# A change to a kernel

A Trainium2 kernel in raw Bass. Each change is traced through the code before it is run; then its result is given, and at the end why.

## The inputs

From the reference program:

~~~python
D_MODEL = 1024
BATCH = 1
SEQ = 512
DEPTH = 2
EPS = 1e-6
MLSTM_HEADS = 4
MLSTM_HEAD_DIM = 128
MLSTM_WIDTH = MLSTM_HEADS * MLSTM_HEAD_DIM
MLSTM_CHUNK = 128
CONV_GROUPS = 4
CONV_CH = D_MODEL // 2
CONV_K = 3
IN0_WIDTH = 4 * MLSTM_WIDTH + 2 * MLSTM_HEADS + 3 * CONV_CH
MIX0_WIDTH = MLSTM_WIDTH + CONV_CH
SB_HEADS = 16
SB_HEAD_DIM = D_MODEL // SB_HEADS
SB_BLOCK = 128
PEER_HEADS = 8
PEER_NKEYS = 128
PEER_EXPERTS = PEER_NKEYS * PEER_NKEYS
PEER_QDIM = 256
PEER_HALF = PEER_QDIM // 2
PEER_TOPK = 16
PEER_TOKEN_BLOCK = 128
kernel_name = "hybrid_mlstm_conv_stickbreak_peer"
_drawn_inputs = setup_inputs
def setup_inputs(seed: int = 0) -> dict:
    key = jax.random.key(seed)
    ks = iter(jax.random.split(key, 40))
    nrm = lambda shape, s: jax.random.normal(next(ks), shape, jnp.float32) * s
    gain = lambda n: 1.0 + 0.02 * jax.random.normal(next(ks), (n,), jnp.float32)
    D = D_MODEL
    inp = {}
    inp["x"] = nrm((BATCH, SEQ, D), 1.0)
    inp["c"] = nrm((BATCH, D), 1.0)
    inp["l0_ada_w"] = nrm((D, 6 * D), 0.2 * D ** -0.5)
    inp["l0_ada_b"] = nrm((6 * D,), 0.01)
    inp["l0_norm_mix"] = gain(D)
    inp["l0_w_in"] = nrm((D, IN0_WIDTH), D ** -0.5)
    inp["l0_b_igate"] = nrm((MLSTM_HEADS,), 0.5)
    inp["l0_b_fgate"] = jnp.linspace(3.0, 6.0, MLSTM_HEADS, dtype=jnp.float32) + nrm((MLSTM_HEADS,), 0.1)
    inp["l0_conv_w"] = nrm((CONV_K, CONV_CH), CONV_K ** -0.5)
    inp["l0_mlstm_norm"] = gain(MLSTM_WIDTH)
    inp["l0_w_out"] = nrm((MIX0_WIDTH, D), MIX0_WIDTH ** -0.5)
    inp["l0_norm_ffn"] = gain(D)
    inp["l0_peer_wq"] = nrm((D, PEER_HEADS * PEER_QDIM), D ** -0.5)
    inp["l0_peer_k1"] = nrm((PEER_NKEYS, PEER_HALF), PEER_HALF ** -0.5)
    inp["l0_peer_k2"] = nrm((PEER_NKEYS, PEER_HALF), PEER_HALF ** -0.5)
    inp["l0_peer_u"] = nrm((PEER_EXPERTS, D), D ** -0.5)
    inp["l0_peer_v"] = nrm((PEER_EXPERTS, D), PEER_HEADS ** -0.5)
    inp["l1_ada_w"] = nrm((D, 6 * D), 0.2 * D ** -0.5)
    inp["l1_ada_b"] = nrm((6 * D,), 0.01)
    inp["l1_norm_mix"] = gain(D)
    inp["l1_w_qkv"] = nrm((D, 3 * D), D ** -0.5)
    inp["l1_q_norm"] = gain(SB_HEAD_DIM)
    inp["l1_k_norm"] = gain(SB_HEAD_DIM)
    inp["l1_w_out"] = nrm((D, D), D ** -0.5)
    inp["l1_norm_ffn"] = gain(D)
    inp["l1_peer_wq"] = nrm((D, PEER_HEADS * PEER_QDIM), D ** -0.5)
    inp["l1_peer_k1"] = nrm((PEER_NKEYS, PEER_HALF), PEER_HALF ** -0.5)
    inp["l1_peer_k2"] = nrm((PEER_NKEYS, PEER_HALF), PEER_HALF ** -0.5)
    inp["l1_peer_u"] = nrm((PEER_EXPERTS, D), D ** -0.5)
    inp["l1_peer_v"] = nrm((PEER_EXPERTS, D), PEER_HEADS ** -0.5)
    return inp
def setup_inputs(seed=0):
    import zlib
    import numpy as np
    out = dict(_drawn_inputs(seed))
    spreads = {}
    factors = {'l0_b_igate': 43.312,
     'l0_mlstm_norm': 2.868,
     'l1_ada_b': 2.75,
     'l1_norm_mix': 3.281,
     'l1_q_norm': 6.577,
     'l1_k_norm': 6.454,
     'l1_norm_ffn': 10.156}
    for name, (base, spread) in spreads.items():
        noise = np.random.default_rng([zlib.crc32(name.encode()), seed]).standard_normal(out[name].shape)
        drawn = base * np.exp(spread * noise) if base else spread * noise
        out[name] = __import__('jax').numpy.asarray(drawn.astype(out[name].dtype))
    for name, factor in factors.items():
        out[name] = (out[name] * factor).astype(out[name].dtype)
    return out
~~~

## The kernel

This version passes the check below. Parts that the changes do not touch are left out, as marked.

~~~python
from contextlib import ExitStack
import concourse.bass as bass
from concourse import mybir
F32 = mybir.dt.float32
F32R = mybir.dt.float32r
BF16 = mybir.dt.bfloat16
U32 = mybir.dt.uint32
ALU = mybir.AluOpType
ACT = mybir.ActivationFunctionType
AX_X = mybir.AxisListType.X
ds = bass.ds
P = 128
SEQ = 512
D = 1024
DC = D // P
EPS = 1e-6
CH = SEQ // P
HEADS = 4
SB_HEADS = 16
HD = D // SB_HEADS
# ... lines 21 to 28 left out
QUAD = 4
FETCHED = P
DENSE_T = SEQ - FETCHED
DENSE_C = DENSE_T // P
PICKS = PH * TOPK
U_ROWS, V_ROWS = 4, 4
# ... lines 35 to 56 left out
def dot_beside(v):
    i, r = divmod(v - 2, V_DOT_EVERY)
    return U_DOTS + i if r == 0 and 0 <= i < PICKS - U_DOTS else None
Z_AT = V_DOT_EVERY * (PICKS - U_DOTS - 1) + 4
assert Z_AT < Z_HALF
# ... lines 62 to 65 left out
MASKED = -1.0e30
HEADS_FROM = 13
ADA_FROM = 6
NO_SIGN = 0x7FFFFFFF
N_IN = 29
N_OUT = DC
# ... lines 72 to 75 left out
OUT0 = IN0 + N_IN
WQ0 = OUT0 + N_OUT
# ... lines 78 to 80 left out
WQ1 = OUT1 + N_OUT
# ... lines 82 to 85 left out
OUTP = (OUT0, OUT1)
RING = 4
LEAD = 3
ADA = 6 * DC
def evacuators():
    dense = "a" * NKEYS + "n" * (NKEYS - DC) + "d" * DC
    layer = "d" * N_OUT + "a" * N_WQ + dense
    return "a" * N_IN + layer + "a" * N_QKV + layer
COUNTS = {"scores": N_WQ, "sc": N_WQ, "ranked": N_WQ, "gate_arg": 1, "gate_exp": 1, "ex": 3, "ex_tp": 3,
          "exT": 5, "hot": QUADS, "one": QUADS, "one_lo": QUADS, "gate_lo": 1, "g_mm": QUADS, "g_hi": QUADS, "g_out": QUADS, "stored0": 16 * PIECES * ((STORED + 1) // 2), "stored1": 16 * PIECES * (STORED // 2), "picked": 2,
          "h_rows": 1, "h_copied": 1, "v_row": 16 * PICKS // V_ROWS, "dotted": PICKS, "z_gel": 2,
          "added": PICKS, "acc": DENSE_C - 1, "y_rows": 2 * DENSE_C, "turned": DC,
          "gel_stored": 16 * (NKEYS // 4 - 1), "unit0": 16 * NKEYS // UNIT - 16, "unit1": 16 * NKEYS // UNIT, "product": NKEYS, "a_hi": NKEYS,
          "acted": NKEYS}
NORMS = ("n0", "f0", "n1", "f1")
NORM_COUNTS = {"sq": DC, "acc": DC, "var": 1, "std": 1, "root": 1, "rstd": 1, "y": DC, "hi": DC, "lo": DC}
BY_VECTOR = {"n0": 0, "f0": DC - 1, "n1": DC // 2, "f1": DC - 1}
SHIFT = {"n0": (0, 0), "f0": (0, 3 * DC), "n1": (1, 0), "f1": (1, 3 * DC)}
def counted(layer):
# ... lines 105 to 116 stand in the diff
def emptied(kind, t):
    return EVAC[:t + 1].count(kind)
def build(nc, stream, x_t, c, ada, ada_b, gains, gate_b, conv_w, mnorm, keys, qk_norm, u0, v0, u1, v1, out_t):
    ctx = ExitStack()
    base = -(-nc.sbuf_base // 64) * 64
    limit = nc.sbuf_usable_end
    place = [base]
    def sb(name, shape, dt=F32):
        size = mybir.dt.size(dt)
        for n in shape[1:]:
            size *= n
        t = nc.alloc_sbuf_tensor_at(name, shape, dt, offset=place[0])
        place[0] += -(-size // 64) * 64
        assert place[0] <= limit, (name, place[0], limit)
        return t
    ident = sb("ident", [P, P])
    identb = sb("identb", [P, P], BF16)
    ones = sb("ones", [P, P])
    mean = sb("mean", [P, 1])
    root_mean = sb("root_mean", [P, CH])
    halfones = sb("halfones", [P, P])
# ... lines 138 to 144 stand in the diff
    gain = sb("gain", [P, 4, DC])
    scol = sb("scol", [P, 4, DC])
    g1p = sb("g1p", [P, 4, DC])
    gateb = sb("gateb", [HEADS, 2])
    convw = sb("convw", [P, HEADS, 3])
    mnormc = sb("mnormc", [P, HEADS])
    qkn = sb("qkn", [P, 2])
    keysT = sb("keysT", [P, 2, 2, NKEYS])
    cvec = sb("cvec", [P, D])
    adacol = sb("adacol", [P, 2])
    grant = sb("grant", [P, 1])
    hot_at = place[0]
    ada_w = sb("ada_w", [P, 2, D])
    raw = sb("raw", [P, RING, D])
    w_hi = sb("w_hi", [P, RING, D], F32R)
    w_lo = sb("w_lo", [P, RING, D], F32R)
    xT = sb("xT", [P, DC, SEQ])
    h_hi_at = place[0]
    h_hi = sb("h_hi", [P, DC, SEQ], F32R)
# ... lines 164 to 169 stand in the diff
    sq = sb("sq", [P, 2, SEQ])
    acc = sb("acc", [P, SEQ])
    hw = sb("hw", [P, DC, SEQ])
    assert place[0] <= limit
    place[0] = arena
    qT = sb("qT", [P, HEADS, SEQ])
    kT = sb("kT", [P, HEADS, SEQ])
    vT = sb("vT", [P, HEADS, SEQ])
    oT = sb("oT", [P, HEADS, SEQ])
    temp_at = place[0]
    cbT = sb("cbT", [P, HEADS, SEQ])
    ccT = sb("ccT", [P, HEADS, SEQ])
    chT = sb("chT", [P, HEADS, SEQ])
    rrow = sb("rrow", [HEADS, CH, P])
    mrow = sb("mrow", [HEADS, CH, P])
    iwrow = sb("iwrow", [HEADS, CH, P])
    emrow = sb("emrow", [HEADS, CH, P])
    wrow = rrow
    v_nat = sb("v_nat", [P, CH, 2 * P])
    k_nat = sb("k_nat", [P, CH - 1, P])
    state = sb("state", [P, CH - 1, 2 * P])
    gcols = sb("gcols", [P, 2, CH, HEADS])
# ... lines 192 to 199 stand in the diff
    li = sb("li", [HEADS, CH, P])
    lf = sb("lf", [HEADS, CH, P])
    t1 = sb("t1", [HEADS, CH, P])
    scanb = sb("scanb", [HEADS, 2, CH, P + P // 2])
    scanm = sb("scanm", [HEADS, 2, CH, P + P // 2])
    assert place[0] <= temp_at + 3 * HEADS * SEQ * 4
    place[0] = arena
    aq = sb("aq", [P, DC, SEQ])
    ak = sb("ak", [P, DC, SEQ])
    av = sb("av", [P, CH, D])
    work_at = place[0]
# ... lines 211 to 215 left out
    assert place[0] <= arena + 64 * KB
    place[0] = work_at
# ... lines 218 to 224 left out
    place[0] = arena
    ada_out = sb("ada_out", [P, ADA_SPARE, D])
    place[0] = arena + 64 * KB
    ada_mid = sb("ada_mid", [P, ADA_SPARE, D])
    place[0] = arena
    sc = sb("sc", [P, N_WQ, CH, NKEYS])
    place[0] = arena
    pick = sb("pick", [P, TOPK, CH * PH, TOPK])
    place[0] = arena + N_WQ * SEQ * 4
# ... lines 234 to 244 left out
    ranked_end = place[0]
    place[0] = arena + N_WQ * SEQ * 4
# ... lines 247 to 249 left out
    place[0] = ranked_end
    assert place[0] <= limit - 4 * SEQ * 4
    place[0] = arena
# ... lines 253 to 258 left out
    place[0] = max(place[0], ranked_end)
# ... lines 260 to 264 left out
    assert place[0] <= limit - 4 * DENSE_T * 4 - (limit % 64)
    place[0] = arena
    y_rows = sb("y_rows", [P, DENSE_C, D])
    place[0] = hot_at
    plane = sb("plane", [P, 2, QUAD, 2, NKEYS], F32R)
    gel_at = limit - 4 * DENSE_T * 4 - (limit % 64)
    place[0] = gel_at
    gel = sb("gel", [P, 4, DENSE_T])
    place[0] = arena
    gates = sb("gates", [P, 2, STORED, UNIT, BATCH])
    gin = sb("gin", [P, 2, UNIT, DENSE_T])
    place[0] = arena + 2 * NKEYS * BATCH * 4
    a_hi = sb("a_hi", [P, A_RING, DENSE_T], F32R)
    a_lo = sb("a_lo", [P, A_RING, DENSE_T], F32R)
    assert place[0] <= ranked_end
    place[0] = h_lo_at
    v_rows = sb("v_rows", [P, V_ROWS, D])
    place[0] = h_hi_at
# ... lines 283 to 289 left out
    misc = [gbank[i // 2][:, 2 * (i % 2):2 * (i % 2) + 2].rearrange("p t n e -> p (t n e)") for i in range(4)]
# ... lines 291 to 297 left out
    def S(name):
        if name not in sems:
            sems[name] = ctx.enter_context(nc.semaphore(name))
        return sems[name]
# ... lines 302 to 316 left out
    def _(sp_):
# ... lines 318 to 350 left out
        for layer in range(2):
# ... lines 352 to 359 left out
            for t in range(DENSE[layer] + FIRST_UNIT_AT + UNIT_LEAD, v0_ + NKEYS):
                u, r = divmod(t - v0_ + 1, UNIT)
# ... lines 362 to 364 left out
            done = v0_ + NKEYS
        sp_.wait_ge(S("out_stored"), 16 * DC)
    @block.gpsimd
    def _(pool):
        def link(ins, n=[0]):
            n[0] += 1
            ins.then_inc(S("pool_link"), 1)
            pool.wait_ge(S("pool_link"), n[0])
        for dst, src in ((adab, ada_b), (gain, gains), (gateb, gate_b), (convw, conv_w), (mnormc, mnorm),
# ... lines 374 to 386 stand in the diff
                               pattern=[[-1, P]], channel_multiplier=1)
        pool.affine_select(out=causal[:], in_=causal[:], compare_op=ALU.is_ge, fill=0.0, base=0,
                           pattern=[[1, P]], channel_multiplier=-1)
        pool.affine_select(out=halfones[:, 0:HD], in_=halfones[:, 0:HD], compare_op=ALU.is_ge, fill=0.0,
                           base=HD - 1, pattern=[[0, HD]], channel_multiplier=-1)
        pool.affine_select(out=halfones[:, HD:], in_=halfones[:, HD:], compare_op=ALU.is_ge, fill=0.0,
                           base=-HD, pattern=[[0, HD]], channel_multiplier=1)
        pool.iota(iota[:], [[1, P]], base=0, channel_multiplier=0,
                  allow_small_or_imprecise_dtypes=True).then_inc(S("const_ready"), 1)
        def low(t, off=0):
            s = t % RING
            pool.wait_ge(split_hi, t + 1 + off)
            pool.tensor_tensor(w_lo[:, s, :], raw[:, s, :], w_hi[:, s, :].bitcast(F32),
                               ALU.subtract).then_inc(split_lo, 1)
        def lows(first, end):
            wait(pool, split_lo, first)
            rounds = (end - first) // RING
            with pool.Fori(0, rounds) as i:
                for t in range(first, first + RING):
                    low(t, i * RING)
            for t in range(first + rounds * RING, end):
                low(t)
# ... lines 409 to 420 left out
        def peer(layer):
# ... lines 422 to 433 left out
            for j in range(PICKS):
                v_fetch(layer, j)
                dotted = dot_beside(j - V_ROWS)
                if dotted is not None and dotted + U_ROWS - 1 < PICKS:
                    u_fetch(layer, dotted + U_ROWS - 1)
        lows(0, DENSE0 + U_EARLY + LOW_AHEAD)
        peer(0)
        lows(DENSE0 + 2 * NKEYS, DENSE1 + U_EARLY + LOW_AHEAD)
        peer(1)
    @block.scalar
    def _(act):
        def high(t, off=0):
            if t >= N_TILES:
                return
            s = t % RING
            act.wait_ge(landed[s], 16 * (t // RING + 1) + off * (16 // RING))
            wait(act, tile_done, t - RING + 1 + off)
            act.activation(w_hi[:, s, :], raw[:, s, :], ACT.Copy).then_inc(split_hi, 1)
        def link(ins, n=[0]):
            n[0] += 1
            ins.then_inc(S("act_link"), 1)
            act.wait_ge(S("act_link"), n[0])
# ... lines 456 to 462 left out
        def ada_load(n):
            b = n % 4
            wait(act, S("ada_used"), n - 3)
            act.dma_start((ada_w, ada_more)[b // 2][:, b % 2, :], ada[2 * DC + n]).then_inc(S(f"ada{b}"), 16)
        def v_ada_load(i):
            act.wait_ge(S("ada_used"), 4 * DC + V_COL + max(i - 1, 0))
            act.dma_start(ada_w[:, i % 2, :], ada[6 * DC + V_COL + i]).then_inc(S(f"ada{i % 2}"), 16)
        def spare_load(tile, col, first, i):
            if i >= ADA_SPARE:
# ... lines 472 to 477 stand in the diff
        act.activation(cvec[:], cvec[:], ACT.Silu).then_inc(S("silu"), 1)
        for k in range(DC):
            square("n0", k, (S("x_landed"), 16))
        def norm(tag):
            l, part = SHIFT[tag]
            act.wait_ge(S("norm_var"), normed(tag, "var") + 1)
            act.activation(root_mean[:], root_mean[:], ACT.Sqrt).then_inc(S("norm_std"), 1)
            for k in range(DC):
                act.wait_ge(S("norm_y"), normed(tag, "y") + k + 1)
                act.activation(h_hi[:, k, :], hw[:, k, :], ACT.Identity, bias=mod[:, l, part + k:part + k + 1]
                               ).then_inc(S("norm_hi"), 1)
        norm("n0")
        ada_load(0)
        ada_load(1)
        def row_log():
            act.wait_ge(S("row_abs"), 1)
            act.preload_act_table_set("natural_log_exp_and_others")
            link(act.activation(t1[:], t1[:], ACT.Exp, scale=-1.0))
            act.activation(t1[:], t1[:], ACT.Ln, bias=1.0).then_inc(S("row_ln"), 1)
        def row_exps():
            act.wait_ge(S("row_m"), 1)
# ... lines 499 to 511 stand in the diff
                               ACT.Copy).then_inc(S("v_nat"), 1)
                act.wait_ge(S("d_arg"), h + 1)
                act.activation(pt[:], pt[:], ACT.Exp, scale=-1.0).then_inc(S("d_exp"), 1)
# ... lines 515 to 520 stand in the diff
                act.wait_ge(S("hm_var"), h + 1)
                act.activation(den_w[:, h, :], den_w[:, h, :], ACT.Sqrt).then_inc(S("hm_std"), 1)
        def conv_high(k):
            act.wait_ge(S("conv"), k + 1)
# ... lines 525 to 531 stand in the diff
                conv_high(0)
            b = bank[t % RING]
            e = emptied_sem["a"]
            which, k = divmod(m - 1, 4)
            if m == 0:
                act.activation(li[:], b[0:HEADS, :].rearrange("p (c n) -> p c n", c=CH), ACT.Copy)
                act.activation(lf[:], b[32:32 + HEADS, :].rearrange("p (c n) -> p c n", c=CH), ACT.Copy
                               ).then_inc(e, 1)
            elif which == 0:
                act.activation(qT[:, k, :], b[:], ACT.Copy, scale=float(P) ** -0.5).then_inc(e, 1)
            elif which == 6:
                act.activation(oT[:, k, :], b[:], ACT.Sigmoid).then_inc(e, 1)
            else:
# ... lines 545 to 550 stand in the diff
                act.wait_ge(S("norm_lo"), normed("n0", "lo") + DC)
            if ADA_FROM - 1 <= m < ADA_FROM + 14:
# ... lines 553 to 565 stand in the diff
        mixed(HEADS - 1)
        def projected_out(layer):
            for m in range(N_OUT):
                t = OUTP[layer] + m
                if m or layer:
                    high(t + LEAD)
                square(f"f{layer}", m, (emptied_sem["d"], emptied("d", t)))
                if m == 0:
                    for i in range(ADA_SPARE):
                        spare_load(ada_out, (0, OUT1_COL)[layer], (0, OUT_DOTS + QKV_DOTS)[layer], i)
# ... lines 576 to 579 left out
        def peer(layer):
            past = counted(layer)
            norm(f"f{layer}")
            def scores_out(m):
                act.wait_ge(S("scores"), past["scores"] + m + 1)
                act.activation(sc[:, m, :, :], misc[m % 2][:].rearrange("p (c n) -> p c n", c=CH),
                               ACT.Copy).then_inc(S("sc"), 1)
            for m in range(N_WQ):
                t = WQ[layer] + m
                high(t + LEAD)
                act.wait_ge(tile_done, t + 1)
                wait(act, S("scores"), past["scores"] + m - 1)
                act.activation(qs[:, m % 2, :], bank[t % RING][:], ACT.Copy
# ... lines 593 to 598 left out
            def u_tile(n, off=0, quads=()):
                t, s = t0 + n, n % 4
                high(t + LEAD, off)
# ... lines 602 to 616 left out
            for n in range(2):
                last = act.activation(h_rows[:, n * SEQ:(n + 1) * SEQ], misc[2 + n][:], ACT.Copy)
# ... lines 619 to 626 left out
            act.activation(ex[:, 2, :, :], ex[:, 2, :, :], ACT.Exp).then_inc(S("gate_exp"), 1)
# ... lines 628 to 630 left out
            for n in range(2):
                act.activation(exT[:, n, :], misc[n][:, 0:DENSE_T], ACT.Copy).then_inc(S("exT"), 1)
            act.activation(gate_hi, misc[2][:, 0:DENSE_T], ACT.Copy).then_inc(S("exT"), 1)
            act.activation(keys_at, iota[:], ACT.Copy).then_inc(S("exT"), 1)
            act.wait_ge(S("exT"), past["exT"] + 3)
            act.activation(high_part, gate_hi.bitcast(F32), ACT.Copy).then_inc(S("exT"), 1)
            def low_planes(q):
# ... lines 638 to 640 left out
                for u in range(QUAD):
                    last = act.activation(plane[:, q % 2, u, 1, :], hot[:, q % 2, 1, u, :].bitcast(F32), ACT.Copy,
                                          scale=gate_lo[:, QUAD * q + u:QUAD * q + u + 1])
                last.then_inc(S("one_lo"), 1)
            def gates_high(q):
# ... lines 646 to 649 left out
                act.activation(stage[:, b % 2, :, o:o + QUAD], gbank[q % 2][:, :, 0].rearrange("p t e -> p e t"),
                               ACT.Copy).then_inc(S("g_hi"), 1)
# ... lines 652 to 656 left out
            def a_high(n, off=0):
                x = gel[:, n % 4, :] if n < KEPT else gin[:, n // UNIT % 2, n % UNIT, :]
                act.wait_ge(S("product"), past["product"] + n + 1 + off)
                act.activation(a_hi[:, n % A_RING, :], x, ACT.Copy).then_inc(S("a_hi"), 1)
# ... lines 661 to 677 left out
            for v in range(NKEYS):
# ... lines 679 to 682 left out
                high(t0 + NKEYS + v + LEAD)
# ... lines 684 to 693 left out
            for c in range(DENSE_C):
                summed(c)
                act.activation(y_rows[:, c, 0:SEQ], sums[c][0][:], ACT.Copy).then_inc(S("y_rows"), 1)
# ... lines 697 to 702 left out
        act.activation(negtri_r[:], negtri[:], ACT.Copy)
        act.activation(negones_r[:], ones[:], ACT.Copy, scale=-1.0).then_inc(S("neg"), 1)
        act.activation(half_r[:], halfones[:], ACT.Copy).then_inc(S("half_r"), 1)
# ... lines 706 to 708 left out
        def v_out(k):
            act.wait_ge(S("av_tp"), k + 1)
            act.activation(av[:, :, k * P:(k + 1) * P], misc[k % 2][:].rearrange("p (c n) -> p c n", c=CH),
                           ACT.Copy).then_inc(S("av_out"), 1)
        for m in range(N_QKV):
            t = QKV1 + m
            high(t + LEAD)
            act.wait_ge(tile_done, t + 1)
            if m < 2 * DC:
# ... lines 718 to 720 left out
                act.activation(qf[:, m % 2, :], bank[t % RING][:], ACT.Copy
                               ).then_inc(emptied_sem["a"], 1)
            else:
# ... lines 724 to 726 left out
                act.activation(qf[:, m % 2, :], bank[t % RING][:], ACT.Copy
# ... lines 728 to 739 left out
        def sticks(h):
            for j in range(CH):
                act.wait_ge(S("z_abs"), CH * h + j + 1)
                zs = sp[:, h % 2, j, j * P:]
                act.activation(zs, zs, ACT.Exp, scale=-1.0).then_inc(S("z_exp"), 1)
                act.wait_ge(S("z_exp"), CH * h + j + 1)
                act.activation(zs, zs, ACT.Ln, bias=1.0).then_inc(S("z_ln"), 1)
        def stick_highs(h):
            wait(act, S("logw"), CH * h)
            for j in range(CH):
                act.wait_ge(S("sp"), CH * h + j + 1)
                act.activation(sp_hi[:, j, j * P:], sp[:, h % 2, j, j * P:], ACT.Copy
                               ).then_inc(S("sp_hi"), 1)
        def weights(h):
            for j in range(CH):
                act.wait_ge(S("logw"), CH * h + together[j])
                wait(act, S("att_out"), h)
                act.activation(att[:, j, j * P:], zq(h, j, j), ACT.Exp).then_inc(S("att"), 1)
        def mixed(h):
            o = HD * (h % 2)
            act.wait_ge(S("att_out"), h + 1)
            act.activation(h_hi[o:o + HD, h // 2, :], obank(h)[o:o + HD, :], ACT.Copy
# ... lines 762 to 779 left out
    def _(pe):
# ... lines 781 to 813 left out
        def v_tile(layer, v):
# ... lines 815 to 822 left out
            for c in range(DENSE_C):
                own = slice(c * P, (c + 1) * P)
                ah, al = a_hi[:, v % A_RING, own], a_lo[:, v % A_RING, own]
                for a, w in ((ah, hi), (al, hi), (ah, lo)):
                    for half in range(2):
                        mm = pe.matmul(sums[c][half][:], a, w[:, half * SEQ:(half + 1) * SEQ],
                                       start=(v == 0 and a is ah and w is hi), stop=(v == NKEYS - 1 and w is lo))
# ... lines 830 to 832 left out
        def turn_sums(layer):
# ... lines 834 to 836 left out
            for k in range(DC):
# ... lines 838 to 840 left out
                for c in range(CH):
                    rows = y_rows[:, c, own] if c < DENSE_C else fetched[:, own]
                    last = pe.transpose(misc[k % 4][:, c * P:(c + 1) * P], rows, ident[:])
                last.then_inc(S("turned"), 1)
        def norm(tag):
# ... lines 846 to 858 left out
            for c in range(CH):
                last = pe.matmul(misc[1][:, c * P:(c + 1) * P], root_mean[:, c:c + 1].to_broadcast([P, P]), ident[:],
                                 start=True, stop=True)
            last.then_inc(S("norm_rstd"), 1)
        def begin(t):
            pe.wait_ge(split_lo, t + 1)
            if t >= RING:
                pe.wait_ge(emptied_sem[EVAC[t - RING]], emptied(EVAC[t - RING], t - RING))
        def highs(t, k, first):
            w = slice(k * P, (k + 1) * P)
            pe.matmul(bank[t % RING][:], w_hi[:, t % RING, w], h_hi[:, k, :], start=first, stop=False)
            pe.matmul(bank[t % RING][:], w_lo[:, t % RING, w], h_hi[:, k, :], start=False, stop=False)
        def lows(t, k, last):
            mm = pe.matmul(bank[t % RING][:], w_hi[:, t % RING, k * P:(k + 1) * P], h_lo[:, k, :], start=False,
                           stop=last)
            if last:
                mm.then_inc(tile_done, 1)
        def first_tiles(tag, t0):
            for t in (t0, t0 + 1):
                begin(t)
                for k in range(DC):
                    if t == t0:
                        pe.wait_ge(S("norm_hi"), normed(tag, "hi") + k + 1)
                    highs(t, k, k == 0)
            for t in (t0, t0 + 1):
                for k in range(DC):
                    if t == t0:
                        pe.wait_ge(S("norm_lo"), normed(tag, "lo") + k + 1)
                    lows(t, k, k == DC - 1)
        def ring_by_rows(t0, ks, by_rows, hi_ready, lo_ready):
            for n, k in enumerate(ks[:by_rows]):
                hi_ready(k)
                for t in range(t0, t0 + RING):
                    if n == 0:
                        begin(t)
                    highs(t, k, n == 0)
                lo_ready(k)
                for t in range(t0, t0 + RING):
                    lows(t, k, False)
            for t in range(t0, t0 + RING):
                for k in ks[by_rows:]:
                    if t == t0:
                        hi_ready(k)
                    highs(t, k, False)
                    if t == t0:
                        lo_ready(k)
                    lows(t, k, k == ks[-1])
        pe.wait_ge(S("const_ready"), 1)
        norm("n0")
        def head_work(h, step):
            if step == 0:
                wait(pe, S("hm_var"), h)
                for k in range(CH - 1):
                    last = pe.transpose(misc[2][:, k * P:(k + 1) * P], kT[:, h, k * P:(k + 1) * P], ident[:])
                last.then_inc(S("k_tp"), 1)
# ... lines 914 to 927 stand in the diff
                for k in range(CH - 1):
                    b = (misc[3], misc[3], misc[0])[k]
                    o = (0, 2 * P, 0)[k]
                    last = pe.matmul(b[:, o:o + 2 * P], k_nat[:, k, :], v_nat[:, k, :], start=True, stop=True)
                last.then_inc(S("state_mm"), 1)
            elif step == 2:
                pe.wait_ge(S("pt"), h + 1)
                pe.wait_ge(S("qw"), h + 1)
                pe.wait_ge(S("state"), h + 1)
                for b, vn, st, done in ((misc[1], lambda k: ones[:], P, "den"),
                                        (misc[2], lambda k: v_nat[:, k, 0:P], 0, "num")):
                    for k in range(CH):
                        c_ = slice(k * P, (k + 1) * P)
                        last = pe.matmul(b[:, c_], vn(k), pt[:, c_], start=True, stop=(k == 0))
                        if k:
# ... lines 943 to 949 stand in the diff
                pe.matmul(misc[3][:], ones[:], qw[:, h, :], start=True, stop=True).then_inc(S("hm_ss"), 1)
        for m in range(N_IN):
            if m == 0:
                ring_by_rows(IN0, [*range(DC)], DC - 2, lambda k: pe.wait_ge(S("norm_hi"), normed("n0", "hi") + k + 1),
                             lambda k: pe.wait_ge(S("norm_lo"), normed("n0", "lo") + k + 1))
            elif m >= RING:
                h_tile(IN0 + m)
            if m == 7:
                pe.wait_ge(S("row_r"), 1)
                for k in range(CH):
                    last = pe.transpose(misc[0][:, k * HEADS:(k + 1) * HEADS], rrow[:, k, :],
                                        ident[0:HEADS, 0:HEADS])
                last.then_inc(S("r_tp"), 1)
# ... lines 963 to 969 stand in the diff
                for k in range(CH):
                    last = pe.transpose(misc[1][:, k * HEADS:(k + 1) * HEADS], wrow[:, k, :],
                                        ident[0:HEADS, 0:HEADS])
# ... lines 973 to 978 stand in the diff
        def mixed_high(k):
            if k < HEADS:
                pe.wait_ge(S("mix_hi"), k + 1)
            else:
                pe.wait_ge(S("conv_hi"), k - HEADS + 1)
        def mixed_low(k):
            if k < HEADS:
# ... lines 986 to 993 stand in the diff
            norm(f"f{layer}")
            def scores(m):
                pe.wait_ge(emptied_sem["a"], emptied("a", WQ[layer] + m))
                wait(pe, S("sc"), past["sc"] + m - 1)
                for k in range(CH):
                    last = pe.matmul(misc[m % 2][:, k * P:(k + 1) * P], qs[:, m % 2, k * P:(k + 1) * P],
                                     keysT[:, layer, m % 2, :], start=True, stop=True)
                last.then_inc(S("scores"), 1)
            for m in range(N_WQ):
# ... lines 1003 to 1010 left out
            def turn_h():
                for k in range(DC):
                    out = gbank[1][:].rearrange("p t n e -> p (t n) e")[:, k, :]
                    for n, h in enumerate((h_hi, h_lo)):
# ... lines 1015 to 1080 left out
        def logits(h):
            o, m = HD * (h % 2), h // 2
            for j in range(CH):
# ... lines 1084 to 1087 left out
                last = pe.matmul(zq(h, j, j)[:, 0:P], identb[:], masked[:], start=False, stop=True,
# ... lines 1089 to 1122 left out
        for m in range(N_OUT):
# ... lines 1124 to 1126 left out
    def _(dve):
        links = [0]
        def link(ins):
            links[0] += 1
            ins.then_inc(S("dve_link"), 1)
            dve.wait_ge(S("dve_link"), links[0])
        def ada_dot(row, dst):
            dve.tensor_tensor_reduce(row, row, cvec[:], 1.0, 0.0, ALU.mult, ALU.add, dst).then_inc(S("ada_used"), 1)
# ... lines 1135 to 1160 left out
        def norm(tag, n):
# ... lines 1162 to 1165 left out
            for k in range(DC):
                dve.wait_ge(S("norm_y"), normed(tag, "y") + k + 1)
                dve.wait_ge(S("norm_hi"), normed(tag, "hi") + k + 1)
                dve.scalar_tensor_tensor(out=h_lo[:, k, :], in0=hw[:, k, :], scalar=mod[:, l, part + k:part + k + 1],
                                         in1=h_hi[:, k, :].bitcast(F32), op0=ALU.add, op1=ALU.subtract
# ... lines 1171 to 1196 left out
        def first_low(k):
            dve.wait_ge(S("norm_hi"), normed("n0", "hi") + k + 1)
            dve.scalar_tensor_tensor(out=h_lo[:, k, :], in0=hw[:, k, :], scalar=mod[:, 0, k:k + 1],
                                     in1=h_hi[:, k, :].bitcast(F32), op0=ALU.add, op1=ALU.subtract
# ... lines 1201 to 1216 left out
        link(dve.memset(small[:], 0.0))
        dve.wait_ge(S("row_ln"), 1)
        link(dve.scalar_tensor_tensor(out=scanb[:, 0, :, H:], in0=lf[:], scalar=0.0, in1=t1[:],
                                      op0=ALU.min, op1=ALU.subtract))
# ... lines 1221 to 1226 left out
        link(dve.tensor_tensor(rrow[:], li[:], bsum, ALU.subtract))
# ... lines 1228 to 1231 left out
        for k in range(CH):
            link(dve.tensor_tensor(small[:, 1, k:k + 1], small[:, 0, k:k + 1], cm[:, k, P - 1:P], ALU.max))
            link(dve.tensor_tensor(small[:, 0, k + 1:k + 2], small[:, 1, k:k + 1], bsum[:, k, P - 1:P], ALU.add))
        for k in range(CH):
            last = dve.tensor_scalar(mrow[:, k, :], cm[:, k, :], small[:, 0, k:k + 1], None, ALU.max)
        link(last)
        dve.tensor_scalar(small[:, 2, 0:CH], small[:, 1, 0:CH], -1.0, None, ALU.mult)
        dve.tensor_tensor(emrow[:], mrow[:], bsum, ALU.add).then_inc(S("row_m"), 1)
# ... lines 1240 to 1244 left out
            first_ada(n)
        dve.wait_ge(S("r_tp"), 1)
        dve.tensor_copy(gcols[:, 0, :, :], misc[0][:, 0:CH * HEADS].rearrange("p (c h) -> p c h", c=CH)
                        ).then_inc(S("cols"), 1)
        for n in range(4, 2 * (11 - ADA_FROM)):
            first_ada(n)
        dve.wait_ge(S("decay_mm"), 1)
        dve.tensor_copy(decay_b[:], misc[2][:, 0:CH * HEADS].rearrange("p (h c) -> p h c", c=CH)
                        ).then_inc(S("cols"), 1)
# ... lines 1254 to 1259 stand in the diff
        def head_work(h, step):
            w0, w1, w2, hm = pt[:], qw[:, h, :], den_w[:, h, :], qT[:, h, :]
            if step == 0:
                dve.wait_ge(S("k_tp"), h + 1)
                for k in range(CH - 1):
                    last = dve.tensor_scalar(k_nat[:, k, :], misc[2][:, k * P:(k + 1) * P],
                                             gcols[:, 1, k, h:h + 1], None, ALU.mult)
                last.then_inc(S("kw"), 1)
                dve.wait_ge(S("m_mm"), h + 1)
                link(dve.tensor_tensor(by_chunk(w0), by_chunk(misc[0][:]),
                                       gcols[:, 0, :, h:h + 1].to_broadcast([P, CH, P]), ALU.subtract))
# ... lines 1271 to 1274 left out
                dve.tensor_tensor(by_chunk(w0), by_chunk(w0), causal[:].unsqueeze(1).to_broadcast([P, CH, P]),
                                  ALU.mult).then_inc(S("pt"), 1)
            elif step == 1:
# ... lines 1278 to 1289 left out
            elif step == 2:
# ... lines 1291 to 1296 left out
            else:
# ... lines 1298 to 1300 left out
                if h == HEADS - 1:
                    for k in range(HEADS):
                        dve.wait_ge(S("conv_hi"), k + 1)
                        dve.tensor_tensor(h_lo[:, HEADS + k, :], chT[:, k, :], h_hi[:, HEADS + k, :].bitcast(F32),
                                          ALU.subtract).then_inc(S("conv_lo"), 1)
# ... lines 1306 to 1310 left out
        def mix(h):
            dve.wait_ge(emptied_sem["a"], N_IN - HEADS + h + 1)
            dve.scalar_tensor_tensor(out=qT[:, h, :], in0=qT[:, h, :], scalar=mnormc[:, h:h + 1],
                                     in1=oT[:, h, :], op0=ALU.mult, op1=ALU.mult).then_inc(S("mix"), 1)
        def mix_low(h):
            dve.wait_ge(S("mix"), h + 1)
            dve.wait_ge(S("mix_hi"), h + 1)
            dve.tensor_tensor(h_lo[:, h, :], qT[:, h, :], h_hi[:, h, :].bitcast(F32), ALU.subtract
# ... lines 1319 to 1329 left out
        for m in range(11, N_IN):
# ... lines 1331 to 1333 left out
            if N_IN - HEADS < m:
                mix(m - N_IN + HEADS - 1)
            if m >= HEADS_FROM:
                head_work(*divmod(m - HEADS_FROM, 4))
# ... lines 1338 to 1348 left out
        def output(layer):
            for m in range(N_OUT):
# ... lines 1351 to 1357 left out
                if layer and 1 <= m < N_OUT - 2:
                    for n in range((0, 0, 2, 4, 7, 10)[m], (0, 2, 4, 7, 10, 12)[m]):
                        spare_dot(ada_out, OUT1_COL + n, OUT_DOTS + QKV_DOTS + n)
                elif layer == 0 and 3 <= m < N_OUT - 2:
# ... lines 1362 to 1364 left out
        def peer(layer):
# ... lines 1366 to 1371 left out
            def step(instructions):
# ... lines 1373 to 1375 left out
            def top16(values, spare, v, i):
                r = range(CH)
                step([lambda c=c: dve.max(v(c)[:, 0:8], values(c)) for c in r])
                step([lambda c=c: dve.max_index(i(c)[:, 0:8], v(c)[:, 0:8], values(c)) for c in r] +
                     [lambda c=c: dve.match_replace(spare(c), v(c)[:, 0:8], values(c), LOWEST) for c in r])
                step([lambda c=c: dve.max(v(c)[:, 8:16], spare(c)) for c in r])
# ... lines 1382 to 1390 left out
            def choose(h):
                at = 0
                for first, end, w in PAIRS:
                    n = end - first
                    last = dve.tensor_tensor(
                        cand[:, :, at:at + n * w].rearrange("p c (a b) -> p c a b", a=n),
                        v16[:, :, h, 0, first:end].unsqueeze(3).to_broadcast([P, CH, n, w]),
                        v16[:, :, h, 1, 0:w].unsqueeze(2).to_broadcast([P, CH, n, w]), ALU.add)
                    at += n * w
                link(last)
                step(top16(lambda c: cand[:, c, :], lambda c: cand2[:, c, :],
# ... lines 1402 to 1406 left out
            dve.tensor_tensor(ex[:, 2, :, :, :], topv[:], topv[:, :, :, 0:1].to_broadcast([P, CH, PH, TOPK]),
                              ALU.subtract).then_inc(S("gate_arg"), 1)
# ... lines 1409 to 1417 left out
            dve.tensor_tensor(i16d[:, :, :, 1:], i16f[:, :, :, 1:], i16f[:, :, :, 0:TOPK - 1], ALU.subtract)
            link(dve.tensor_tensor(pos[:, 1], at_pair, pos[:, 0], ALU.bitwise_and))
            link(dve.tensor_copy(posf[:, 1], pos[:, 1]))
            for half in range(2):
                for k in range(TOPK):
                    last = dve.scalar_tensor_tensor(
                        out=pick[:, k], in0=posf[:, half].rearrange("p (h k) -> p h k", k=TOPK), scalar=float((PAIR_FROM[k], k)[half]),
                        in1=i16d[:, :, half, k:k + 1].to_broadcast(ranks), op0=ALU.is_ge, op1=ALU.mult)
# ... lines 1426 to 1433 left out
            dve.tensor_tensor(ex[:, 2, :, :, :], ex[:, 2, :, :, :],
                              red[:].unsqueeze(3).to_broadcast([P, CH, PH, TOPK]), ALU.mult
# ... lines 1436 to 1444 left out
            dve.tensor_tensor(gate_lo[:], misc[2][:, 0:DENSE_T], gate_hi.bitcast(F32), ALU.subtract
                              ).then_inc(S("gate_lo"), 1)
            dve.wait_ge(S("gate_lo"), past["gate_lo"] + 1)
            def low(t, off=0):
                s = t % RING
                dve.wait_ge(split_hi, t + 1 + off)
                dve.tensor_tensor(w_lo[:, s, :], raw[:, s, :], w_hi[:, s, :].bitcast(F32),
                                  ALU.subtract).then_inc(split_lo, 1)
            def one_hots(q):
# ... lines 1454 to 1457 left out
                dve.tensor_tensor(hot[:, q % 2], keys_at.unsqueeze(1).unsqueeze(1).to_broadcast(full),
                                  exT[:, 0:2, tok].unsqueeze(3).to_broadcast(full),
# ... lines 1460 to 1462 left out
                dve.tensor_tensor(plane[:, q % 2, :, 0, :], hot[:, q % 2, 1].bitcast(F32),
                                  high_part[:, tok].unsqueeze(2).to_broadcast(wide), ALU.mult
# ... lines 1465 to 1473 left out
            def dot(j):
                row = u_rows[:, j % U_ROWS, :]
                dve.wait_ge(S(f"u_row{layer}_{j % U_ROWS}"), 16 * (j // U_ROWS + 1))
                dve.tensor_tensor_reduce(row, row, h_rows[:], 1.0, 0.0, ALU.mult, ALU.add, z[:, j:j + 1]
                                         ).then_inc(S("dotted"), 1)
            def add_row(j):
# ... lines 1480 to 1483 left out
                row = v_rows[:, j % V_ROWS, :]
                dve.wait_ge(S(f"v_row{j % V_ROWS}"), past["v_row"] + 16 * (j // V_ROWS + 1))
                if j == 0:
                    add = dve.tensor_scalar(fetched[:], row, share[:, 0:1], None, ALU.mult)
                else:
                    dve.wait_ge(S("added"), past["added"] + j)
                    add = dve.scalar_tensor_tensor(out=fetched[:], in0=row, scalar=share[:, j:j + 1], in1=fetched[:],
# ... lines 1491 to 1506 left out
            def a_low(n, off=0):
# ... lines 1508 to 1510 left out
                dve.tensor_tensor(lo, x, hi.bitcast(F32), ALU.subtract
# ... lines 1512 to 1528 left out
            for v in range(NKEYS):
# ... lines 1530 to 1533 left out
                if dot_beside(v) is not None:
# ... lines 1535 to 1564 left out
        def square_low(m):
            dve.wait_ge(emptied_sem["a"], emptied("a", QKV1 + m))
            dve.tensor_tensor(qsq_lo[:], qsq[:, m % 2, :], qsq_hi[:, m % 2, :].bitcast(F32),
                              ALU.subtract).then_inc(S("qsq_lo"), 1)
        square_low(0)
        for m in range(2 * DC):
# ... lines 1571 to 1577 left out
            which, k = divmod(m, DC)
# ... lines 1579 to 1599 left out
        def stick_lows(h):
            for j in range(CH):
                dve.wait_ge(S("sp_hi"), CH * h + j + 1)
                dve.tensor_tensor(sp_lo[:, j, j * P:], sp[:, h % 2, j, j * P:], sp_hi[:, j, j * P:].bitcast(F32),
                                  ALU.subtract).then_inc(S("sp_lo"), 1)
        def mixed_low(h):
            o = HD * (h % 2)
            dve.wait_ge(S("o_hi"), h + 1)
            dve.tensor_tensor(h_lo[o:o + HD, h // 2, :], obank(h)[o:o + HD, :],
                              h_hi[o:o + HD, h // 2, :].bitcast(F32), ALU.subtract).then_inc(S("o_lo"), 1)
        sticks(0)
        stick_lows(0)
        for h in range(SB_HEADS):
            if h + 1 < SB_HEADS:
                sticks(h + 1)
            if h:
                mixed_low(h - 1)
            if h + 1 < SB_HEADS:
                stick_lows(h + 1)
        mixed_low(SB_HEADS - 1)
# ... lines 1620 to 1666 left out
~~~

## The check

Each version is built for the chip and then run in the instruction-level simulator with its race detector on. The run must end, and the outputs must be finite and agree with the reference within bounds. A version can fail by a data race, a semaphore race, a deadlock, NaN or inf, wrong values, a read of memory that it has not written, or a refusal by the build. The simulator fills memory that was never written with NaN and refuses most reads of bytes that still belong to an earlier tile.

## Change 1, to the kernel above

~~~diff
--- before.py
+++ after.py
@@ -105,12 +105,14 @@
     return {name: n * layer for name, n in COUNTS.items()}
 def normed(tag, name):
     return NORMS.index(tag) * NORM_COUNTS[name]
+LOW_ROW = 32
 OUT_DOTS, V_DOTS, QKV_DOTS = 6, 18, 12
 V_COL = OUT_DOTS
 QKV_COL = V_COL + V_DOTS
 OUT1_COL = QKV_COL + QKV_DOTS
 N_ADA = 10 * DC
 ADA_SPARE = 4
+OUT_FIRST = 3
 DOTS_AHEAD = 4
 EVAC = evacuators()
 assert len(EVAC) == N_TILES
@@ -138,7 +140,7 @@
     negtri = sb("negtri", [P, P])
     masked = sb("masked", [P, P], BF16)
     causal = sb("causal", [P, P])
-    rowsel = sb("rowsel", [HEADS, HEADS, P])
+    rowsel = sb("rowsel", [LOW_ROW + HEADS, HEADS, P], F32R)
     iota = sb("iota", [P, P])
     mod = sb("mod", [P, 2, ADA])
     adab = sb("adab", [P, 2, ADA])
@@ -164,6 +166,9 @@
     h_lo_at = place[0]
     h_lo = sb("h_lo", [P, DC, SEQ], F32R)
     arena = place[0]
+    place[0] = h_lo_at
+    rowsel_f = sb("rowsel_f", [LOW_ROW + HEADS, HEADS, P])
+    place[0] = arena
     KB = 1024
     ada_first = sb("ada_first", [P, DC, 2, D])
     place[0] = arena + 64 * KB
@@ -192,8 +197,9 @@
     decay_b = sb("decay_b", [P, HEADS, CH])
     small = sb("small", [HEADS, 4, CH + 1])
     pt = sb("pt", [P, SEQ])
-    assert place[0] <= arena + 80 * KB
-    place[0] = arena + 80 * KB
+    rows = sb("rows", [LOW_ROW + HEADS, 3, CH, P], F32R)
+    assert place[0] <= arena + 82 * KB
+    place[0] = arena + 82 * KB
     ada_more = sb("ada_more", [P, 2, D])
     qw, den_w = kT, vT
     place[0] = temp_at
@@ -374,13 +380,16 @@
                          (keysT, keys), (qkn, qk_norm)):
             pool.dma_start(dst[:], src).then_inc(S("small_landed"), 16)
         for t, v in ((ident, 0.0), (identb, 0.0), (ones, 1.0), (mean, 1.0 / D), (halfones, 1.0), (negtri, -1.0),
-                     (masked, MASKED), (causal, 1.0), (rowsel, 0.0)):
-            last = pool.memset(t[:], v)
-        link(last)
+                     (masked, MASKED), (causal, 1.0)):
+            pool.memset(t[:], v)
+        sel = rowsel_f[:]
+        link(pool.memset(sel, 0.0))
         for t in (ident, identb):
             pool.affine_select(out=t[:], in_=t[:], compare_op=ALU.not_equal, fill=1.0, base=0,
                                pattern=[[-1, P]], channel_multiplier=1)
-        pool.affine_select(out=rowsel[:], in_=rowsel[:], compare_op=ALU.not_equal, fill=1.0, base=0,
+        pool.affine_select(out=sel, in_=sel, compare_op=ALU.not_equal, fill=1.0, base=0,
+                           pattern=[[-1, HEADS], [0, P]], channel_multiplier=1)
+        pool.affine_select(out=sel, in_=sel, compare_op=ALU.not_equal, fill=1.0, base=-LOW_ROW,
                            pattern=[[-1, HEADS], [0, P]], channel_multiplier=1)
         for t in (negtri, masked):
             pool.affine_select(out=t[:], in_=t[:], compare_op=ALU.is_ge, fill=0.0, base=0,
@@ -472,6 +481,8 @@
                 act.wait_ge(S("ada_used"), 4 * DC + col + i - ADA_SPARE + 1)
             b = (first + i) % ADA_SPARE
             act.dma_start(tile[:, b, :], ada[6 * DC + col + i]).then_inc(S(f"ada_spare{b}"), 16)
+        act.wait_ge(S("const_ready"), 1)
+        act.activation(rowsel[:], rowsel_f[:], ACT.Copy)
         for t in range(RING):
             high(t)
         act.wait_ge(S("c_landed"), 16)
@@ -499,13 +510,16 @@
             for k in range(CH):
                 mp = small[:, 0, k:k + 1]
                 act.activation(iwrow[:, k, :], mrow[:, k, :], ACT.Exp, scale=-1.0, bias=mp)
+                act.activation(rows[0:HEADS, 1, k, :], mrow[:, k, :], ACT.Exp, scale=-1.0, bias=mp)
                 act.activation(small[:, 3, k:k + 1], small[:, 1, k:k + 1], ACT.Exp, scale=-1.0, bias=mp)
+            act.activation(rows[0:HEADS, 0], mrow[:], ACT.Copy)
+            act.activation(rows[0:HEADS, 2], emrow[:], ACT.Exp, scale=-1.0)
             act.activation(emrow[:], emrow[:], ACT.Exp, scale=-1.0).then_inc(S("row_exp"), 1)
             act.wait_ge(S("r_tp"), 1)
             for k in range(CH):
                 last = act.activation(wrow[:, k, :], rrow[:, k, :], ACT.Exp, bias=small[:, 2, k:k + 1])
             last.then_inc(S("row_w"), 1)
-        def head_work(h, step):
+        def head_work(h, step, beside=None):
             if step == 0:
                 act.wait_ge(S("v_tp"), h + 1)
                 act.activation(v_nat[:, :, 0:P], misc[3][:].rearrange("p (c n) -> p c n", c=CH),
@@ -515,6 +529,8 @@
             elif step == 2:
                 act.wait_ge(S("den"), h + 1)
                 act.activation(den_w[:, h, :], misc[1][:], ACT.Abs).then_inc(S("den_abs"), 1)
+                if beside is not None:
+                    high(beside)
                 act.wait_ge(S("hm"), h + 1)
                 act.activation(qw[:, h, :], qT[:, h, :], ACT.Square).then_inc(S("hm_sq"), 1)
             elif step == 3:
@@ -525,7 +541,7 @@
             act.activation(h_hi[:, HEADS + k, :], chT[:, k, :], ACT.Copy).then_inc(S("conv_hi"), 1)
         for m in range(N_IN):
             t = IN0 + m
-            if m:
+            if 0 < m < N_IN - 1:
                 high(t + LEAD)
             act.wait_ge(tile_done, t + 1)
             if m == N_IN - 1:
@@ -545,6 +561,9 @@
                 act.activation((kT, vT, cbT, ccT, chT)[which - 1][:, k, :], b[:], ACT.Copy).then_inc(e, 1)
             if m == 1:
                 row_log()
+            if m == 2:
+                act.activation(rows[:].rearrange("p r c t -> p (r c) t"), ones[0:LOW_ROW + HEADS].unsqueeze(1).to_broadcast(
+                    [LOW_ROW + HEADS, 3 * CH, P]), ACT.Copy, scale=0.0)
             if m == 8:
                 row_exps()
             if m == ADA_FROM - 1:
@@ -553,13 +572,13 @@
                 ada_load(2 * (m - ADA_FROM) + 4)
                 ada_load(2 * (m - ADA_FROM) + 5)
             if HEADS_FROM <= m < N_IN - 1:
-                head_work(*divmod(m - HEADS_FROM, 4))
+                head_work(*divmod(m - HEADS_FROM, 4), beside=t + 1 + LEAD if m == N_IN - 2 else None)
         def mixed(h):
             act.wait_ge(S("mix"), h + 1)
             act.activation(h_hi[:, h, :], qT[:, h, :], ACT.Copy).then_inc(S("mix_hi"), 1)
-        high(OUT0 + LEAD)
         for k in range(1, HEADS):
             conv_high(k)
+        high(OUT0 + LEAD)
         for h in range(HEADS - 1):
             mixed(h)
         head_work(HEADS - 1, 3)
@@ -914,14 +933,14 @@
                 for k in range(CH):
                     last = pe.transpose(misc[3][:, k * P:(k + 1) * P], vT[:, h, k * P:(k + 1) * P], ident[:])
                 last.then_inc(S("v_tp"), 1)
-                pe.matmul(misc[0][:], rowsel[:, h, :], mrow[:], start=True, stop=True).then_inc(S("m_mm"), 1)
+                pe.matmul(misc[0][:], rowsel[:, h, :], rows[:, 0], start=True, stop=True).then_inc(S("m_mm"), 1)
                 for k in range(CH):
                     c_ = slice(k * P, (k + 1) * P)
                     last = pe.matmul(misc[1][:, c_], kT[:, h, c_], qT[:, h, c_], start=True, stop=True)
                 last.then_inc(S("qk_mm"), 1)
             elif step == 1:
                 pe.wait_ge(S("kw"), h + 1)
-                pe.matmul(misc[2][:], rowsel[:, h, :], iwrow[:], start=True, stop=True
+                pe.matmul(misc[2][:], rowsel[:, h, :], rows[:, 1], start=True, stop=True
                           ).then_inc(S("iw_mm"), 1)
                 pe.wait_ge(S("v_nat"), h + 1)
                 pe.wait_ge(S("d_arg"), h + 1)
@@ -943,7 +962,7 @@
                             last = pe.matmul(b[:, c_], state[:, k - 1, st:st + P], qw[:, h, c_],
                                              start=False, stop=True)
                     last.then_inc(S(done), 1)
-                pe.matmul(misc[0][:], rowsel[:, h, :], emrow[:], start=True, stop=True
+                pe.matmul(misc[0][:], rowsel[:, h, :], rows[:, 2], start=True, stop=True
                           ).then_inc(S("em_mm"), 1)
             else:
                 pe.wait_ge(S("hm_sq"), h + 1)
@@ -963,7 +982,8 @@
             if m == 10:
                 pe.wait_ge(S("row_exp"), 1)
                 for h in range(HEADS):
-                    last = pe.matmul(misc[2][:, h * CH:(h + 1) * CH], rowsel[:, h, :], small[:, 3, 0:CH],
+                    last = pe.matmul(misc[2][:, h * CH:(h + 1) * CH], rowsel[0:HEADS, h, :].bitcast(F32),
+                                     small[:, 3, 0:CH],
                                      start=True, stop=True)
                 last.then_inc(S("decay_mm"), 1)
                 pe.wait_ge(S("row_w"), 1)
@@ -973,6 +993,7 @@
                 last.then_inc(S("w_tp"), 1)
             if m == HEADS_FROM:
                 pe.wait_ge(S("cols"), 3)
+                pe.wait_ge(S("row_low"), 1)
                 pe.wait_ge(emptied_sem["a"], emptied("a", IN0 + 12))
             if m >= HEADS_FROM:
                 head_work(*divmod(m - HEADS_FROM, 4))
@@ -986,8 +1007,18 @@
                 pe.wait_ge(S("mix_lo"), k + 1)
             else:
                 pe.wait_ge(S("conv_lo"), k - HEADS + 1)
-        ring_by_rows(OUT0, [*range(HEADS, DC), *range(HEADS)], HEADS, mixed_high, mixed_low)
-        for m in range(RING, N_OUT):
+        def out_tiles():
+            for k in [*range(HEADS, DC), *range(HEADS)]:
+                mixed_high(k)
+                for t in range(OUT0, OUT0 + OUT_FIRST):
+                    if k == HEADS:
+                        begin(t)
+                    highs(t, k, k == HEADS)
+                mixed_low(k)
+                for t in range(OUT0, OUT0 + OUT_FIRST):
+                    lows(t, k, k == HEADS - 1)
+        out_tiles()
+        for m in range(OUT_FIRST, N_OUT):
             h_tile(OUT0 + m)
         def peer(layer):
             past = counted(layer)
@@ -1254,6 +1285,10 @@
         dve.wait_ge(S("w_tp"), 1)
         dve.tensor_copy(gcols[:, 1, :, :], misc[1][:, 0:CH * HEADS].rearrange("p (c h) -> p c h", c=CH)
                         ).then_inc(S("cols"), 1)
+        dve.wait_ge(S("row_exp"), 1)
+        for n, row in enumerate((mrow, iwrow, emrow)):
+            last = dve.tensor_tensor(rows[LOW_ROW:, n], row[:], rows[0:HEADS, n].bitcast(F32), ALU.subtract)
+        last.then_inc(S("row_low"), 1)
         dve.wait_ge(S("cols"), 3)
         def by_chunk(ap):
             return ap.rearrange("p (c n) -> p c n", c=CH)
~~~

### Trace

1. The diff, hunk by hunk.
- Constants `LOW_ROW = 32`, `OUT_FIRST = 3`.
- `rowsel` becomes F32R on 36 partitions, still 2048 B per partition.
- `rowsel_f` (F32, 36 partitions) is laid over `h_lo`.
- `rows` [36,3,CH,P] F32R follows `pt`; `ada_more` moves from 80 to 82 KB.
- Pool: memsets, one `link`, then two `affine_select`s on `sel`.
- ACT: waits `const_ready`, copies `rowsel_f` to `rowsel`.
- ACT `row_exps`: writes rows 0:4 of the three planes.
- ACT: zeroes `rows` at m == 2; `high` calls move (`beside`, after `conv_high`).
- PE: K=36 matmuls into misc[0] and misc[2]; decay uses a bitcast; new wait on `row_low`; `out_tiles` with three tiles.
- DVE: writes `rows[LOW_ROW:]`, increments `row_low`.

2. Space. From arena: qT to oT take 32 KB, three conv buffers reach 56, four row buffers 64, `v_nat` 68, `k_nat` 69.5, `state` 72.5, then `gcols` 128 B, `decay_b` 64 B, `small` 80 B padded to 128, `pt` 2 KB. That is 74.5 KB plus 320 B, and `rows` adds 3·4·128·4 = 6144 B. The end is 82752 B against 82·1024 = 83968 B. The assertion holds.

3. Does `rows` overlay live data? `sq` sits at 64–68 KB, `acc` at 68–70, `hw` at 70–86, so `rows` lies in `hw`. The zero write at m == 2 follows `act.wait_ge(tile_done, t + 1)`. Tile 2 finishes only after `ring_by_rows` has waited `norm_lo` for all eight k, and those increments come from the last DVE reads of `hw`. The moved `ada_more` also overlaps `hw`, but its first load stands behind the `norm_lo` wait at m == ADA_FROM - 1. Both close. `ada_mid` covers 64–80 KB; its loads are in left-out lines.

4. Is `rowsel_f` safe over `h_lo`? The first write of `h_lo` is `first_low`, after `norm_hi`, which ACT increments after its copy of `rowsel_f`. ACT is strict FIFO, so that copy is behind it. PE first uses `rowsel` at m == 10 after `row_exp`, a later ACT increment. Closed.

5. Contents of `rows`. Partitions 4–31 get 0 by `scale=0.0` over finite ones; partitions 0–3 are rewritten at m == 8; partitions 32–35 are written by DVE after `row_exp`. PE waits `row_low` at m == 13 before any read. Both DVE inputs start at partition 0, the output at 32, so the two-quadrant input case does not arise. The selector has ones at p = h and p = 32 + h, so the product gives hi + lo. In `row_exps`, plane 2 reads `emrow` before the in-place Exp, so it holds the exponent and DVE later subtracts it from the finished `emrow`. The values are right.

6. Operand dtypes: `rowsel` and `rows` are both F32R and both are written as F32R by ACT or DVE. The decay matmul pairs `rowsel[0:HEADS]...bitcast(F32)` with F32 `small`. Legal.

7. Ring order. At m = 27, `high(30)` runs, then `divmod(14, 4)` = (3, 2) and `beside` = 27 + 1 + 3 = 31, so `high(31)` follows. It needs `tile_done` 28, already awaited. At m = 28 none runs; later `high(32)` needs 29, reached in that iteration. `projected_out` starts with `high(33)` at m = 1 and needs 30, which `out_tiles` gives. The sequence 30, 31, 32, 33 is unbroken.

8. `out_tiles`: k runs 4..7, 0..3. `begin` fires at k = 4 for tiles 29, 30, 31, start is set at k = 4, stop and `tile_done` at k = 3. Tile 31 needs `split_lo` 32, supplied by `high(31)`, before `mixed`. `h_tile(32)` needs `split_lo` 33 from `high(32)`, before `mixed`. No cycle appears. Eight tiles are all covered by 3 plus range(3, 8).

9. `row_low` cannot deadlock: what DVE needs before it, `decay_mm`, `w_tp` and `row_exp` among it, comes from the work up to m = 10, while PE waits for it at m = 13.

10. Pool constants. The lines are `link(pool.memset(sel, 0.0))`, then the selects on `ident` and `identb`, then `pool.affine_select(out=sel, in_=sel, ... base=0`, and at once `pool.affine_select(out=sel, in_=sel, ... base=-LOW_ROW`. Does anything order the second select's read behind the first's write? The `link` stands before both; `n[0]` is 1 there and no further increment or wait comes between them. Both touch partitions 0–35, the whole 2048 B.

11. Could Pool program order suffice? The Trainium skill's GPSIMD Engine Reference says completion does not hold back the next Pool instruction, and warns of reads from partitions that a different core wrote. Here each core rereads its own partitions, so that warning does not literally reach this pair, and silicon may be right. The page gives no completion wait either. These other self-dependences in the kernel are fenced: memset to select through `link`, ACT Exp to Ln through `link`, `high_part` behind `exT` + 3, DVE `added` on itself. The two `halfones` selects need none, since their columns are disjoint. The new pair is the only printed read-after-write on Pool with no wait.

12. `const_ready` on the closing iota orders consumers after both selects but says nothing between the two.

13. Weighing: layout, ring, precision and the new semaphore hold. The remaining exposure is the adjacent in-place selects on `rowsel_f`, present on every schedule. A detector that asks for a semaphore on same-engine read-after-write would report it at the start of the run. The forecast is a data race there, with a pass possible if Pool order is accepted for one core's own partitions.

Verdict before the run: it fails with a data race (chance of passing: 38 in 100).

### Result

The version failed with a data race.

~~~text
RaceCondition: Single-core race (core 0)
READ(rowsel_f_80) without proper synchronization with prior op WRITE(rowsel_f_80) which is Pool instruction #24, but this READ is only synchronized with Pool instructions through #20.
Prior Instruction I-1033 :  PL TensorScalarAffineSelect out=[dt.float32@rowsel_f_80_set:[[512, 36], [1, 512]]] in=[R[Pool_val_1065353216_1034], dt.float32@rowsel_f_80_set:[[512, 36], [1, 512]]] base=0 pattern=[[-1, 4], [0, 128]] channel_multiplier=1 compare_op=AluOpType.not_equal fill_value=nan 
Current Instruction I-1036 :  PL TensorScalarAffineSelect out=[dt.float32@rowsel_f_80_set:[[512, 36], [1, 512]]] in=[R[Pool_val_1065353216_1037], dt.float32@rowsel_f_80_set:[[512, 36], [1, 512]]] base=-32 pattern=[[-1, 4], [0, 128]] channel_multiplier=1 compare_op=AluOpType.not_equal fill_value=nan 
~~~

## Trying a fix

Steps 10 to 13 found this fault. The prior WRITE, Pool instruction #24, is the `base=0` select on `rowsel_f`; the READ is the `base=-32` select, synchronized only through #20. The repair must supply a completion wait between them, which `link` on the first select gives.

~~~diff
--- before.py
+++ after.py
@@ -388,6 +388,6 @@
             pool.affine_select(out=t[:], in_=t[:], compare_op=ALU.not_equal, fill=1.0, base=0,
                                pattern=[[-1, P]], channel_multiplier=1)
-        pool.affine_select(out=sel, in_=sel, compare_op=ALU.not_equal, fill=1.0, base=0,
-                           pattern=[[-1, HEADS], [0, P]], channel_multiplier=1)
+        link(pool.affine_select(out=sel, in_=sel, compare_op=ALU.not_equal, fill=1.0, base=0,
+                                pattern=[[-1, HEADS], [0, P]], channel_multiplier=1))
         pool.affine_select(out=sel, in_=sel, compare_op=ALU.not_equal, fill=1.0, base=-LOW_ROW,
                            pattern=[[-1, HEADS], [0, P]], channel_multiplier=1)
~~~

The first select now increments `pool_link`, and Pool waits for 2 before it issues the second select, so the write has completed before the read. `link` keeps its own count, and nothing ahead of the wait depends on a later instruction, so no deadlock arises. The two `halfones` selects touch disjoint columns. The risk left is a fault that the early stop hid, in the `rows` overlay, the F32R operands or left-out lines; the printed waits cover the first two. Chance of passing: 87 in 100.

The patched version passed the check.

The pass confirms that the wait for `pool_link` to reach 2, before the second select is issued, is enough for the check; the patched version was not run on a chip. It cures the reported race with a real wait and gives up only the back-to-back issue of the two selects. "The printed waits cover the first two" is false for the F32R operands: no wait bears on a dtype, and their writes by ACT and DVE cover it. No other printed place needs the same mend.

## Why change 1 failed

The deciding rule comes from the message: a Pool read of bytes that an earlier Pool instruction wrote must be ordered by a completion wait or an explicit drain, and issue order does not count. Before the change, one in-place select ran on `rowsel`, fenced from its memset by `link(last)`, so no pair of selects on those bytes existed.

On a chip, likely only the checker objects. Both operands start at partition 0 and cover the same partitions, so each Q7 core rereads its own share. The GPSIMD page warns of partitions that a different core wrote. It does not state that a core's own earlier writes have landed, and no chip run exists (not run).

The trace in hindsight. The forecast was right. Step 10 decided it, and step 11 rightly found that each core rereads its own partitions. The result settles the doubt left in step 13: the checker does not accept Pool order even there.

Step 5 is false in "so it holds the exponent". The line is `act.activation(rows[0:HEADS, 2], emrow[:], ACT.Exp, scale=-1.0)`, so plane 2 holds exp(-`emrow`), the finished value rounded to F32R, and DVE subtracts it from the same exponential in fp32.

The sums in step 2 (82752 B against 83968 B) and the tile counts in steps 7 and 8 recount correctly. Step 3 left the `ada_mid` loads open, as those lines are left out; the patched version passed with them.

To carry over. When a change makes a Pool instruction read bytes that an earlier Pool instruction writes, as where one in-place `affine_select` becomes two on the same buffer, check that a completion wait or an explicit drain stands between them; a fence before the first does not order the second's read.
